# A change to a kernel

A Trainium2 kernel in raw Bass. Each change is traced through the code before it is run; then its result is given, and at the end why.

## The inputs

From the reference program:

~~~python
D_MODEL = 1024
BATCH = 1
SEQ = 1024
DEPTH = 1
CHUNK = 64
HEAD_DIM = 64
PLE_DIM = 256
EPS = 1e-6
A_HEADS = 8
A_KV_HEADS = 2
A_GROUP = A_HEADS // A_KV_HEADS
A_WINDOW = 128
A_BAND_CHUNKS = A_WINDOW // CHUNK
A_WIDTH = A_HEADS * HEAD_DIM
A_QKV = (A_HEADS + 2 * A_KV_HEADS) * HEAD_DIM
B_HEADS = 16
B_HEAD_DIM = 64
B_WIDTH = B_HEADS * B_HEAD_DIM
B_GROUPS = 2
B_STATE = 128
B_CONV = 4
B_XBC = B_WIDTH + 2 * B_GROUPS * B_STATE
B_IN = B_WIDTH + B_XBC + B_HEADS
C_HEADS = 8
C_WIDTH = C_HEADS * HEAD_DIM
C_LEFT_CHUNKS = 8
C_BAND_CHUNKS = C_LEFT_CHUNKS + 1
C_REL_FUTURE = CHUNK - 1
C_REL_PAST = 256
C_REL_SIZE = C_REL_FUTURE + C_REL_PAST + 1
C_QKV = 3 * C_WIDTH
MIX_WIDTH = A_WIDTH + B_WIDTH + C_WIDTH
IN_WIDTH = A_QKV + B_IN + C_QKV
PEER_HEADS = 8
PEER_KEYS = 128
PEER_EXPERTS = PEER_KEYS * PEER_KEYS
PEER_KEY_DIM = 256
PEER_TOPK = 16
PEER_TOKEN_BLOCK = 128
kernel_name = "hybrid_stream_swa_ssd_chunkrel_peer"
~~~

The reference program's inputs, by name, type and shape:

~~~text
x: float32 [1, 1024, 1024]
p: float32 [1, 1, 1024, 256]
mix_norm: float32 [1, 1024]
w_in: float32 [1, 1024, 4880]
a_q_norm: float32 [1, 64]
a_k_norm: float32 [1, 64]
a_sinks: float32 [1, 8]
a_out_norm: float32 [1, 512]
b_conv_w: float32 [1, 4, 1536]
b_conv_b: float32 [1, 1536]
b_dt_bias: float32 [1, 16]
b_a_log: float32 [1, 16]
b_d: float32 [1, 16]
b_out_norm: float32 [1, 1024]
c_q_norm: float32 [1, 64]
c_k_norm: float32 [1, 64]
c_rel_bias: float32 [1, 8, 320]
c_out_norm: float32 [1, 512]
w_out: float32 [1, 2048, 1024]
ffn_norm: float32 [1, 1024]
peer_w_query: float32 [1, 1024, 2048]
peer_sub_keys: float32 [1, 8, 2, 128, 128]
peer_u: float32 [1, 16384, 1024]
peer_v: float32 [1, 16384, 1024]
ple_norm: float32 [1, 1024]
ple_w_gate: float32 [1, 1024, 1024]
ple_w_proj: float32 [1, 256, 1024]
~~~

## The kernel

This version passes the check below. Parts that the changes do not touch are left out, as marked.

~~~python
from contextlib import ExitStack
import numpy as np
import concourse.bass as bass
from concourse import mybir
F32 = mybir.dt.float32
U32 = mybir.dt.uint32
ALU = mybir.AluOpType
ACT = mybir.ActivationFunctionType
AX = mybir.AxisListType
P = 128
SEQ, D = 1024, 1024
TILES = SEQ // P
DCH = D // P
CHUNK, HD = 64, 64
EPS = 1e-6
NEG = -1e30
A_HEADS, A_KV = 8, 2
A_WIDTH, A_QKV = 512, 768
A_PAIRS = A_HEADS // 2
B_WIDTH, B_HEADS, B_GROUPS, B_CONV = 1024, 16, 2, 4
B_HALF = B_WIDTH // B_GROUPS
B_XBC = 1536
XCH = B_XBC // P
B_IN = 2576
C_HEADS, C_WIDTH, C_BAND = 8, 512, 5
C_KEYS = C_BAND * P
C_NEAR = 3 * P
C_FAR = C_KEYS - C_NEAR
REL_PAST, REL_SIZE = 256, 320
PLE = 256
PH, PK, PKD, TOPK = 8, 128, 256, 16
KK = PH * TOPK
GT = 2
GROUPS = TILES // GT
NG = GT * P
RW, UNIT, WCH = 3, 512, 4
RU, RV, Q = 7, 9, 4
STEPS = P // Q
MORE_U, MORE_V = 4, 4
KEPT = 2
GROW_U, GROW_V = 749, 711
EDGE = 4
# ... lines 43 to 49 stand in the diff
BEHIND = PART + LAG
SLOTS = SEQ + BEHIND
LAST = TILES - 1
CLASSES = 4
CLASS = P // CLASSES
CLASS_ROWS = PART // CLASSES
QUARTER = D // Q
QUERY_UNITS = 4
LATER = dict(PE=0, ACT=0, DVE=0, SP=0)
PROJECTED = ("aq", "ck", "cq", "cv")
U_AKV, U_P, U_X, U_Z, U_O, U_Q, UNITS = 0, 1, 9, 15, 19, 27, 35
KEPT_QUERY = 4
KEPT_BLOCKS = (U_O + 4, U_O + 5, U_O + 6, U_O + 7, U_Q + 1, U_O, U_O + 1)
KEPT_WITH = {U_O + 5: U_O + 4, U_O + 1: U_O}
U_HOMES = (3, 5)
CONSTS = dict(mix_gain=DCH, ffn_gain=DCH, out_gain=16, ple_gain=DCH, qk_gain=4, sink=A_HEADS, rows=3 * B_HEADS, taps=XCH * B_CONV, conv_bias=XCH,
              dt_weights=DCH * B_HEADS)
class Chain:
    def __init__(self, eng, sem):
        self.eng, self.sem, self.n = eng, sem, 0
    def link(self, ins):
        self.n += 1
        ins.then_inc(self.sem, 1)
        self.eng.wait_ge(self.sem, self.n)
def blend(*lists):
    at = [((i + 0.5) / len(steps), n, i) for n, steps in enumerate(lists) for i in range(len(steps))]
    return [lists[n][i] for _, n, i in sorted(at)]
def half_of(half):
    return slice(half * 512, (half + 1) * 512)
def tiles_of(g):
    return range(g * GT, g * GT + GT)
def c_items(g, half):
    return [(half * 4 + i, t) for i in range(4) for t in tiles_of(g)]
def c_keys(t):
    return range(max(0, t - C_BAND + 1), t + 1)
def c_units(g, half):
    units = [[]]
    for n, (_, t) in enumerate(c_items(g, half)):
        for k in c_keys(t):
            if len(units[-1]) == 4 or (units[-1] and n - units[-1][0][0] > 1):
                units.append([])
            units[-1].append((n, k))
    return units
def a_steps(g):
    pairs = [(t, p) for t in tiles_of(g) for p in range(A_PAIRS)]
    out = [("a_s", *pairs[0]), ("a_s", *pairs[1]), ("a_t", *pairs[0])]
    for i, (t, p) in enumerate(pairs):
        if i + 2 < len(pairs):
            out.append(("a_s", *pairs[i + 2]))
        if p == A_PAIRS - 1:
            out.append(("a_e", t))
        out.append(("a_v", t, p))
        if p == A_PAIRS - 1:
            out.append(("a_o", t))
        if i + 1 < len(pairs):
            out.append(("a_t", *pairs[i + 1]))
    return out
def project(g, unit):
    return [("p", g, unit, half) for half in range(2)]
def projected_steps(g):
    turn = lambda kind: [("c_turn", t, kind) for t in tiles_of(g)]
    (aq0, aq1), (ck0, ck1), (cq0, cq1), (cv0, cv1) = (project(g, unit) for unit in PROJECTED)
    sums = lambda unit: ("p_sum", g, unit)
    norm = lambda kind: ("hnorm", g, kind)
    if g:
        return ([("p", g, "akv", 1), aq0, sums("akv"), aq1, ck0, sums("aq"), ("root", g, "a"), ck1, norm("a"), sums("ck"), ("root", g, "ck"), cq0]
                + [("a_k", g)] + [("a_turn", t) for t in tiles_of(g)] + [norm("ck"), cq1] + turn("ck")
                + [cv0, sums("cq"), ("root", g, "cq"), cv1, norm("cq")])
    return ([("p", g, "akv", 1), aq0, sums("akv"), aq1, ck0, sums("aq"), ("root", g, "a"), norm("a"), ck1] + [("a_k", g)]
            + [("a_turn", t) for t in tiles_of(g)] + [sums("ck"), ("root", g, "ck"), norm("ck"), cq0, cq1] + turn("ck")
            + [cv0, sums("cq"), ("root", g, "cq"), norm("cq"), cv1] + turn("cq"))
def c_steps(g):
    out = []
    for half in range(2):
        items, units = c_items(g, half), c_units(g, half)
        ahead = 3
        out += [("c_s", g, half, n) for n in range(ahead)]
        for u, parts in enumerate(units):
            out.append(("c_u", g, half, u))
            for n, k in parts:
# ... lines 130 to 132 left out
            if u:
                out.append(("c_v", g, half, u - 1))
        out += [("c_v", g, half, len(units) - 1), ("c_o", g, half)]
    return out
def x_steps(g):
    between = {0: [("dt_soft", g)], 1: [("dt_end", g)], 3: [("cs", g)]} if g else {1: [("cs", g)]}
    out = [("dt", g)] if g else [("dt", g), ("dt_soft", g), ("dt_end", g)]
    for c in range(XCH):
        out.append(("x", g, c))
        out += between.get(c, [])
        if c:
            out.append(("x_conv", g, c - 1))
    return out + [("x_conv", g, XCH - 1)]
def scan_steps(t):
    halves = lambda kind: [(kind, t, c) for c in range(B_GROUPS)]
    sums = [("b_seg", t)] if t < GT else [("b_seg", t, i) for i in range(SEG_PARTS)]
    return sums + halves("b_turn") + [("b_cb", t)] + halves("b_off") + halves("b_diag") + halves("b_state")
def o_order(g):
    if g:
        return [(c, part) for c in range(2) for part in range(4)]
    return [(c, first + i) for first in (0, 2) for c in range(2) for i in range(2)]
def o_steps(g):
    if g == 0:
        return []
    return [("o", g, c, part) for c, part in o_order(g)[:6]]
def own_o(t, *parts):
    steps = [("o1", t, c, part) for c, part in parts or o_order(t // GT)[6 if t >= GT else 0:]]
    if t >= GT:
        return steps
    return [st for step in steps for st in [step] + [("o_add", *step[1:3])] * (step[3] == 3)]
def query_steps(g, units):
    out = []
    for u in units:
        if g and u == 0:
            first, second = ([("p1", t, u, half) for half in range(2)] for t in tiles_of(g))
            even, odd = tiles_of(g)
            out += first[:1] + [("n2_t", even, 1), ("n2", even, 1), ("o_add", odd, 1)] + second[:1] + [("n2_t", odd, 1), ("hold", even), ("n2", odd, 1)] + first[1:] + second[1:]
        else:
            out += project(g, f"q{u}")
        if u == QUERY_UNITS - 2 and g + 1 < GROUPS:
            out = out[:-2] + [("n1", g + 1)] + out[-2:]
        if u == QUERY_UNITS - 1 and g + 1 < GROUPS:
            out = out[:-2] + [("n1_r", g + 1)] + out[-2:]
        out += [(st, t, u) for st in ("q_t", "q_s") for t in tiles_of(g)]
    return out
def front_steps(g):
    out = [] if g else [("n1", g), ("n1_r", g)]
    out += [("n1_t", t, half) for t in tiles_of(g) for half in range(2)]
    a = a_steps(g)
    if g:
        a = a[:3] + [("c_turn", t, "cq") for t in tiles_of(g)] + a[3:]
    out += projected_steps(g) + blend(a, x_steps(g))
    silu, bias = [("x_silu", g)], [("c_bias", g, 0), ("c_bias", g, 1)]
    c, o = c_steps(g), o_steps(g)
    z = [("zh", g, u, half) for u in range(2) for half in range(2)] if g else [("z", t, u) for u in range(2) for t in tiles_of(g)]
    first, second = (scan_steps(t) for t in tiles_of(g))
    gates = [("z_gate", t) for t in tiles_of(g)]
    turned = [[("y_t", "b", t, half) for half in range(2)] for t in tiles_of(g)]
    mixed = [("y_t", which, t, 0) for which in "ac" for t in tiles_of(g)]
    if g == 0:
        beside = blend([[step] for step in c[2:]], [silu + z[1:2], first[:1] + z[2:3]])
        out += bias + c[:2] + z[:1] + [step for steps in beside for step in steps] + first[1:5] + [("y_n", g)] + first[5:6] + z[3:] + mixed
        out += first[6:] + [("z_silu", g)] + gates[:1] + second[1:3] + [("b_n", 0, 1)] + second[3:4] + second[:1]
        blocks, halves = own_o(0), turned_norm(0)
        out += blocks[:1] + turned[0] + second[4:6] + blocks[1:8] + halves[:1] + blocks[8:]
    else:
        out += silu + bias + c + [("y_n", g)] + z + first[:SEG_PARTS] + mixed + first[SEG_PARTS:] + second + [("z_silu", g)] + gates + [("b_n", g * GT, GT)]
        out += o[:2] + turned[0] + turned[1] + o[2:5] + [("o_add", t, 0) for t in tiles_of(g)] + o[5:]
        first, second = (own_o(t) for t in tiles_of(g))
        out += first + [("n2_t", t, 0) for t in tiles_of(g)] + second[:1] + [("o_add", g * GT, 1)] + second[1:]
    return out
def query_of(t, u):
    return [("p1", t, u, half) for half in range(2)], [("q_t", t, u), ("q_s", t, u)]
def turned_norm(t):
    return [("n2_t", t, half) for half in range(2)]
def first_tile():
    first, first_keys = query_of(0, 0)
    second, second_keys = query_of(0, 1)
    tops = [[("top", k, i) for i in range(6)] for k in range(2)]
    scan = scan_steps(1)[6:]
# ... lines 213 to 225 stand in the diff
def norm_no(t):
    return t if t < GT else GT - 1 + t // GT
PACE = dict(n1=0.2, n1_r=0.2, n1_t=1.2, p=4.7, a_k=0.7, a_turn=1.2, c_turn=1.2, a_s=0.9, a_t=1.2, a_v=0.9, c_s=1.2, c_u=1.2, c_v=0.9, x=3.7,
            dt=1.8, cs=0.4, z=4.7, zh=4.7, y_n=9.0, b_seg=1.4, b_turn=1.2, b_cb=1.0, b_off=4.0, b_diag=3.5, b_state=0.6, y_t=1.2, b_n=12.0, o=4.7, n2=4.0, o1=1.8, p1=1.8,
            n2_t=1.2, q_t=1.2, q_s=1.2)
def slot_steps(n):
    t, h, s = n // KK, n // TOPK % PH, n % TOPK
    out = [("slot", n)]
    k, at = divmod(n - TOP_AT, TOPK)
    k += 2
    if 2 <= k < TILES * PH and 0 <= at <= 10 and at % 2 == 0:
        out.append(("top", k, at // 2))
    if 2 <= k < TILES * PH and at == 15:
        out.append(("g_exp", k))
    if 2 <= k - 1 < TILES * PH and at == 4:
        out.append(("g_norm", k - 1))
    if n == 1:
        out.append(("g_norm", 1))
    if t < LAST and h == 6 and s == 8 and through_hbm(t + 1):
        out.append(("un_in", t + 1))
    if n < SEQ and n % PART == PART - 1:
        out.append(("gelu", n // PART))
    if t < LAST and h == PH - 1 and s == TOPK - 1:
        out.append(("un", t + 1))
    if PART < n <= SEQ + 3 and n % PART == 3:
        out.append(("weigh", n // PART - 1))
    done = n - P - BEHIND
    if done % P == 0 and done >= 0:
        out.append(("add", done // P))
    out += class_steps(n)
    row = n + 3 - BEHIND
    if 0 <= row < SEQ and row % (EDGE * Q) == 0:
        out.append(("spread", row // (EDGE * Q)))
    return out
def gate_steps(t):
    return [("g_in", t), ("g_root", t), ("g_p", t), ("g_t", t, 0), ("g_t", t, 1), ("g_mm", t, 0), ("g_mm", t, 1), ("g_sig", t),
            ("g_ple", t, 0), ("g_ple", t, 1), ("g_out", t)]
def class_steps(n):
    out, done = [], n - BEHIND - (SEQ - PART) + 1
    e, row = divmod(done, CLASS_ROWS)
    if done == 0:
        out += [("l_made",), ("l_base",)]
    if done > 0 and row == 0:
        ahead = e - 2
        if ahead >= 0:
            out += [("l_mm", ahead, 1)]
        out += [("l_sum", e - 1)]
        if ahead >= 0:
            out += [("l_sig", ahead), ("l_out", ahead)]
        out += [("l_turn", e - 1)]
    if e > 0 and row == CLASS_ROWS // 2:
        out += [("l_mm", e - 1, 0)]
    if e == CLASSES:
        out += [("l_mm", e - 1, 0), ("l_mm", e - 1, 1), ("l_sig", e - 1), ("l_out", e - 1)]
    return out
def class_of_step(t, c):
    begun = (c - (STEPS - PART // Q)) * Q
    return divmod(begun, CLASS_ROWS) if t == LAST and begun >= 0 else (None, 0)
FRONT_SPANS = [(26, 237), (237, 489), (489, 741)]
GATE_AT = [748 + 37 * t for t in range(LAST)]
def slot_time(n):
    full = BEHIND
    return 1.3 * min(n, full) + 2.6 * max(0, n - full)
def before_slots():
    return front_steps(0) + first_tile()
def beside_slots():
    todo = {}
    def put(n, step):
        todo.setdefault(n, []).append(step)
    late = query_steps(0, [2, 3])
    for n, steps in zip(SECOND_AT, second_tile()):
        for step in steps:
            put(n, step)
    for i, step in enumerate(late):
        put(18 + 8 * i // len(late), step)
    for g, (begin, end) in zip(range(1, GROUPS), FRONT_SPANS):
        steps = front_steps(g) + query_steps(g, range(QUERY_UNITS))
        cost = np.cumsum([PACE.get(st[0], 0.2) for st in steps])
        n, first, last = begin, slot_time(begin), slot_time(end)
        for step, c in zip(steps, cost):
            while n < end - 1 and slot_time(n + 1) < first + (last - first) * c / cost[-1]:
# ... lines 307 to 327 left out
def by_scalar(kind, t, which=None):
# ... lines 329 to 333 left out
class Bank:
    def __init__(self, place, before, waits, begin, done):
        self.place, self.n, self.waits, self.begin, self.done = place, before, waits, begin, done
class BankPlan:
    def __init__(self):
        self.filled, self.copied, self.banks, self.used = {}, {}, {}, {}
        self.last, self.held, self.turn = {}, {}, 0
    def take(self, key, pool, width, copies, counted=True, hold=False):
        free = [b for b in pool if b not in self.held.values()]
        places = [(b,) for b in free] if width == 1 else [(b, b + 1) for b in free if b % 2 == 0 and b + 1 in free]
        place = min(places, key=lambda banks: (max(self.used.get(b, -1) for b in banks), banks))
        name = "b" + "".join(str(b) for b in place)
        waits = sorted({self.last[b] for b in place if b in self.last})
        begin = self.copied.get(name, 0)
        self.banks[key] = Bank(name, self.filled.get(name, 0), waits, begin, begin + copies)
        self.filled[name] = self.filled.get(name, 0) + counted
        self.copied[name] = begin + copies
        self.turn += 1
        for b in place:
# ... lines 353 to 360 left out
def plan_banks():
    plan = BankPlan()
    copies_of = dict(akv=3, aq=2, ck=2, cq=2, cv=1)
    singles = dict(n1_t=1, a_k=GT, a_turn=1, c_turn=1, a_t=1, c_u=1, x=3, z=1, dt=1, b_turn=2, b_cb=2, b_off=1, b_diag=1,
                   b_state=1, y_t=1, n2_t=1, q_t=1, q_s=1, rows=1, w_turn=1, g_p=1, g_t=1)
# ... lines 366 to 370 left out
    for n, step in order:
# ... lines 372 to 428 left out
        elif kind in singles:
            t = at[1] if kind == "y_t" else at[0]
            plan.take(step, pool, 1, 4 if kind in ("n1_t", "y_t", "n2_t", "g_t") and by_scalar(kind, t, at[0] if kind == "y_t" else None) else singles[kind] + (step == ("g_p", LAST)))
# ... lines 432 to 442 left out
class Trunk:
    def __init__(self, nc, ctx, io):
# ... lines 445 to 448 left out
        self.bank = plan.banks
# ... lines 450 to 456 left out
        self.place = {f"b{b}": self.ps[:, b, :] for b in range(8)}
        self.place.update({f"b{b}{b + 1}": two(b) for b in range(0, 8, 2)})
# ... lines 459 to 473 left out
        self.v_ring = sb("v_ring", [P, RV, D])
# ... lines 475 to 589 left out
        self.after = dram("after", (SEQ, D))
# ... lines 591 to 605 left out
        for g in range(GROUPS):
            t = g * GT + GT - 1
            ends = ([("p", g, "akv", 1)] + [("p", g, unit, half) for unit in PROJECTED for half in range(2)]
                    + [("x", g, 2 * j + 1) for j in range(6)] + [("zh", g, u, half) if g else ("z", t, u) for u in range(2) for half in range(2)]
                    + o_steps(g) + [step for step in own_o(t) if step[0] == "o1"]
# ... lines 611 to 615 left out
        used = sorted({b.place for b in self.bank.values()})
        self.filled = {p: sem(f"filled_{p}") for p in used}
# ... lines 618 to 705 left out
def sync_program(nc, sp, k, io):
# ... lines 707 to 710 left out
    def filled(key):
        b = k.bank[key]
        sp.wait_ge(k.filled[b.place], b.n + 1)
    def copied(key):
        b = k.bank[key]
        sp.wait_ge(k.copied[b.place], b.done)
# ... lines 717 to 761 left out
    def before_out(g):
        if g:
            copied(("y_t", "b", g * GT + GT - 1, 1))
# ... lines 765 to 814 left out
    for step in whole_program(LATER["SP"]):
# ... lines 816 to 837 left out
            seg_rows(0)
            seg_rows(1)
        elif step == ("y_n", 0):
            before_out(0)
            load_kept(U_O + 4)
            load_kept(U_O + 5)
        elif step == ("b_diag", 0, 1):
            filled(step)
            load_kept(U_O + 6)
        elif step == ("x", 0, 8):
            load_kept(U_O)
        elif step == ("x", 0, 10):
            load_kept(U_O + 1)
        elif step == ("x", 0, 9):
            load_kept(U_O + 7)
        elif step == ("x", 0, 11):
            load_kept(U_Q + 1)
        elif kind == "y_t" and at[0] == "b" and at[1] >= GT and at[1] % GT == GT - 1 and at[2]:
            before_out(at[1] // GT)
        elif kind == "n2" and (at[0] + at[1]) % GT == 0:
            keep_tiles(at[0] // GT)
        elif kind == "un_in":
            stream_in(*at)
        elif kind == "add" and at[0] < LAST - KEPT:
            sp.wait_ge(k.sum_full, at[0] + 1)
            sp.dma_start(rows(k.after, at[0]), k.tile_io[:, at[0] % 2, :]).then_inc(k.after_out, 16)
        elif kind == "g_load":
            gate_weights()
        elif kind == "g_in":
            gate_tile(*at)
        elif kind == "g_out":
            store(*at)
        elif kind == "l_out":
            store_class(*at)
        for turn in k.block_end.get(step, ()):
            if turn + RW < len(k.in_ring):
                load_block(turn + RW)
    sp.wait_ge(k.stored, 16 * (LAST + CLASSES * Q))
def gpsimd_program(nc, pool, k, io):
    fill = Chain(pool, k.consts_made)
    fill.link(nc.gpsimd.memset(k.ident[:], 0.0))
    fill.link(nc.gpsimd.memset(k.eps[:], EPS))
    fill.link(nc.gpsimd.affine_select(out=k.ident[:], in_=k.ident[:], compare_op=ALU.not_equal, fill=1.0, base=0,
                                      pattern=[[-1, P]], channel_multiplier=1))
    fill.link(nc.gpsimd.memset(k.tri[:], 1.0))
    fill.link(nc.gpsimd.affine_select(out=k.tri[:], in_=k.tri[:], compare_op=ALU.is_ge, fill=0.0, base=0,
                                      pattern=[[1, P]], channel_multiplier=-1))
    fill.link(nc.gpsimd.memset(k.ones[:], 1.0))
    nc.gpsimd.iota(k.dist[:], pattern=[[-1, 2 * P]], base=P, channel_multiplier=1,
                   allow_small_or_imprecise_dtypes=True).then_inc(k.a_dist, 1)
    nc.gpsimd.memset(k.hist[:], 0.0).then_inc(k.zeroed, 1)
    nc.gpsimd.memset(k.state[:], 0.0).then_inc(k.zeroed, 1)
    nc.gpsimd.memset(k.spread[:], 0.0).then_inc(k.zeroed, 1)
    nc.gpsimd.memset(k.neg, -NEG).then_inc(k.ext_made, 1)
    nc.gpsimd.iota(k.steps16[:], pattern=[[1, TOPK]], base=0, channel_multiplier=0,
                   allow_small_or_imprecise_dtypes=True).then_inc(k.steps_made, 1)
    def front_gone():
        pool.wait_ge(k.tile_held, GROUPS - 1)
        pool.wait_ge(k.h_out, 16 * (GROUPS - 1))
        for lt in range(GT):
            b = k.bank["q_s", LAST - GT + 1 + lt, QUERY_UNITS - 1]
            pool.wait_ge(k.copied[b.place], b.done)
    def gather_u(n):
        t, j = divmod(n, KK)
        if n % TOPK == 0:
            pool.wait_ge(k.idx_full, n // TOPK + 1)
        if n == U_HOMES[0]:
            pool.wait_ge(k.w_free, k.half_no["o1", 1, 1, 0] + 1)
        if n == GROW_U:
            front_gone()
        if n >= GROW_U + MORE_U:
            pool.wait_ge(k.u_free, n - RU - MORE_U + 1)
        elif RU <= n < GROW_U:
            pool.wait_ge(k.u_free, n - RU + 1)
        row, here, _ = k.u_slot(n)
        nc.gpsimd.indirect_dma_start(row, None, io["peer_u"][0],
                                     bass.IndirectOffsetOnAxis(ap=k.idx_u[:, t % 2, j:j + 1], axis=0)).then_inc(here, 16)
    def gather_v(n):
        m, r = divmod(n, PART)
        column = r % Q * (PART // Q) + r // Q
# ... lines 918 to 923 stand in the diff
        if n >= GROW_V + MORE_V:
            pool.wait_ge(k.v_free, (n - RV - MORE_V) // Q + 1)
        elif RV <= n < GROW_V:
            pool.wait_ge(k.v_free, (n - RV) // Q + 1)
        row, here, _ = k.v_slot(n)
        nc.gpsimd.indirect_dma_start(row, None, io["peer_v"][0],
                                     bass.IndirectOffsetOnAxis(ap=k.idx_v[:, m % 2, column:column + 1], axis=0)).then_inc(here, 16)
    for kind, *at in whole_program(0):
        if kind == "slot":
            if at[0] < SEQ:
                gather_u(at[0])
            for row in v_rows(at[0]):
                gather_v(row)
def scalar_program(nc, act, k):
    chain = Chain(act, k.act_link)
    act_fn = nc.scalar.activation
    def filled(key):
        b = k.bank[key]
        act.wait_ge(k.filled[b.place], b.n + 1)
        return b, k.place[b.place], k.copied[b.place]
    def copied(key):
        b = k.bank[key]
        act.wait_ge(k.copied[b.place], b.done)
    def root(mean, width):
        return act_fn(mean, mean, ACT.Sqrt, bias=k.eps[:, 0:1], scale=1.0 / width)
    def n1(g):
        if g >= 2:
            act.wait_ge(k.tile_held, g - 1)
            act.wait_ge(k.h_out, 16 * (g - 1))
        if g == 0:
            chain.link(act_fn(k.ms[:, 0:1], k.eps[:], ACT.Sqrt, bias=k.eps[:, 0:1], scale=1.0))
        for lt in range(GT):
            act.wait_ge(k.x_here[lt], 16 * (g + 1))
            mean = k.ms[:, lt:lt + 1]
            chain.link(act_fn(k.xn[:, lt, :], k.x_in[:, lt, :], ACT.Square, accum_out=mean))
            root(mean, D).then_inc(k.n1_root, 1)
    def n1_scale(g):
        for lt in range(GT):
            act.wait_ge(k.n1_rs, GT * g + lt + 1)
            act_fn(k.xn[:, lt, :], k.x_in[:, lt, :], ACT.Copy, scale=k.ms[:, lt:lt + 1]).then_inc(k.xn_full, 1)
    def a_bias(g):
        if g == 0:
            act.wait_ge(k.a_dist, 2)
        act.wait_ge(k.xn_full, GT * (g + 1))
        for i in range(A_HEADS):
            slope = float(np.float32(2.0 ** (-8.0 * (i + 1) / A_HEADS)))
            act_fn(k.a_bias[:, i, :], k.dist[:], ACT.Copy, scale=slope).then_inc(k.a_bias_full, 1)
    def squares(g, unit, lt, src, n, copied_):
        o = k.sq_no[g, unit, lt]
        if o >= 2:
            act.wait_ge(k.sq_sum, o - 1)
        act_fn(k.sq[:, o % 2, 0:n], src, ACT.Square).then_inc(copied_, 1)
    def project(g, unit, half):
        if half == 0:
            return
        for lt, t in enumerate(tiles_of(g)):
            _, ps, copied_ = filled(("p", g, unit, lt))
            if unit == "akv":
                squares(g, unit, lt, ps[:, 0:P], P, copied_)
                act_fn(k.kn_a[:, lt, :], ps[:, 0:P], ACT.Copy).then_inc(copied_, 1)
                act_fn(k.v_a[:, t % 3, :], ps[:, P:2 * P], ACT.Copy).then_inc(copied_, 1)
            elif unit == "aq":
                squares(g, unit, lt, ps, UNIT, copied_)
                act_fn(k.qn_a[:, lt].rearrange("p a s d -> p s a d"), ps.rearrange("p (s a d) -> p s a d", s=2, d=HD),
                       ACT.Copy).then_inc(copied_, 1)
            elif unit == "cv":
                act_fn(k.v_c[:, t % 6, :], ps, ACT.Copy).then_inc(copied_, 1)
            elif unit in ("ck", "cq"):
                squares(g, unit, lt, ps, UNIT, copied_)
                act_fn(k.cn[:, "kq".index(unit[1]), lt, :], ps, ACT.Copy).then_inc(copied_, 1)
            else:
                scaled_query(t, ps, copied_)
    def scaled_query(t, ps, copied_):
        act.wait_ge(k.n2_rs, t + 1)
        act_fn(k.q[:, t % GT, :], ps, ACT.Copy, scale=k.rs[:, t:t + 1]).then_inc(copied_, 1)
    def first_query(t, u, half):
        if half:
            _, ps, copied_ = filled(("p", t // GT, f"q{u}", t % GT))
            scaled_query(t, ps, copied_)
    def head_roots(g, kind):
        last = k.sq_no[g, "aq" if kind == "a" else kind, GT - 1]
# ... lines 1005 to 1126 left out
    def b_turn(t, c):
        b, ps, copied_ = filled(("b_turn", t, c))
        copied(("y_t", "b", t - GT, 1))
# ... lines 1130 to 1156 left out
    def n2(t, n):
# ... lines 1158 to 1175 left out
    def g_exp(kk):
# ... lines 1177 to 1203 left out
    def y_t(which, t, half):
        at = dict(a=0, b=4 + 4 * half, c=12)[which]
        copy_scaled(("y_t", which, t, half), k.yT[:, at:at + 4, t % GT * P:(t % GT + 1) * P], k.out_gain[:, at:at + 4])
# ... lines 1207 to 1253 left out
    def class_sigmoid(e):
        act.wait_ge(k.late_mm, e + 1)
        act.wait_ge(k.late_rs_full, e + 1)
        mixed = k.place[k.bank["l_mm", 0, 0].place][:, e * QUARTER:(e + 1) * QUARTER]
# ... lines 1258 to 1263 left out
    for step in whole_program(LATER["ACT"]):
# ... lines 1265 to 1321 left out
        elif kind == "n2":
            n2(*at)
# ... lines 1324 to 1331 left out
        elif kind == "g_exp":
            g_exp(*at)
# ... lines 1334 to 1337 left out
        elif kind == "y_t" and by_scalar("y_t", at[1], at[0]):
            y_t(*at)
# ... lines 1340 to 1361 left out
def vector_program(nc, dve, k):
# ... lines 1363 to 1368 left out
    def filled(key):
        b = k.bank[key]
        dve.wait_ge(k.filled[b.place], b.n + 1)
        return b, k.place[b.place], k.copied[b.place]
    def copied(key):
        b = k.bank[key]
        dve.wait_ge(k.copied[b.place], b.done)
# ... lines 1376 to 1407 left out
    def square_sums(g, unit):
        for lt in range(GT):
            b = k.bank["p", g, unit, lt]
            at, n = dict(akv=(lt * 10 + 8, 2), aq=(lt * 10, 8), ck=(20 + lt * 8, 8), cq=(36 + lt * 8, 8))[unit]
            dve.wait_ge(k.copied[b.place], b.begin + 1)
# ... lines 1413 to 1450 left out
    def a_o(t):
# ... lines 1452 to 1458 left out
        b = k.bank["a_out", t]
        tt(heads(k.y_a[:, lt, :]), heads(k.place[b.place]), spread_heads(total, A_HEADS), ALU.mult).then_inc(k.copied[b.place], 1)
# ... lines 1461 to 1475 left out
    def c_o(g, half):
# ... lines 1477 to 1480 left out
        b = k.bank["c_out", g, half]
        for lt in range(GT):
            ins = tt(heads(k.y_c[:, lt, half * 256:(half + 1) * 256]), heads(k.place[b.place][:, lt * 256:(lt + 1) * 256]),
                     spread_heads(k.c_sum[:, lt, half * 4:half * 4 + 4], 4), ALU.mult)
            ins.then_inc(k.copied[b.place], 1)
# ... lines 1486 to 1564 left out
    def y_t(which, t, half):
        _, ps, copied_ = filled(("y_t", which, t, half))
# ... lines 1567 to 1575 left out
    def n2(t, n):
# ... lines 1577 to 1588 left out
    def top(kk, step):
# ... lines 1590 to 1620 left out
        else:
            par, at = kk // PH % 2, kk % PH * TOPK
            if kk >= 2 * PH:
                b = k.bank["rows", (kk - 2 * PH) // 2]
                dve.wait_ge(k.filled[b.place], b.n + 1)
# ... lines 1626 to 1635 left out
    def keep_un(t):
# ... lines 1637 to 1642 left out
        else:
            dve.wait_ge(k.row_gain_in, 16)
            for place, count in k.un_before:
                dve.wait_ge(k.copied[place], count)
# ... lines 1647 to 1656 left out
    def weigh(m):
        dve.wait_ge(k.gelu_full, m + 1)
        dve.wait_ge(k.gates_full, 2 * (m + 1))
        if m >= PARTS:
            b = k.bank["w_turn", m - PARTS]
            dve.wait_ge(k.filled[b.place], b.n + 1)
        t, part = m // PARTS, slice(m % PARTS * PART, (m % PARTS + 1) * PART)
        tt(k.weights[:, part], k.dots[:, t % 2, part], k.gates[:, t % 2, part], ALU.mult).then_inc(k.weights_full, 1)
    def add_values(t):
# ... lines 1666 to 1672 left out
        place = k.sum_of(t) if t >= LAST - KEPT else k.tile_io[:, t % 2, :]
        tt(place, k.acc_ps, k.tile_io[:, t % 2, :], ALU.add).then_inc(k.sum_full, 1)
# ... lines 1675 to 1685 left out
        for half in range(2):
# ... lines 1687 to 1692 left out
        for half in range(2):
# ... lines 1694 to 1700 left out
    def class_out(e):
# ... lines 1702 to 1704 left out
        chain.link(tt(gate, k.place[k.bank["l_ple",].place][:, e * QUARTER:(e + 1) * QUARTER], gate, ALU.mult))
# ... lines 1706 to 1716 left out
    for step in whole_program(LATER["DVE"]):
# ... lines 1718 to 1771 left out
        elif kind == "y_t" and not by_scalar("y_t", at[1], at[0]):
            y_t(*at)
# ... lines 1774 to 1776 left out
        elif kind == "n2":
            n2(*at)
# ... lines 1779 to 1810 left out
def tensor_program(nc, pe, k):
# ... lines 1812 to 1814 left out
    def open_(key):
        b = k.bank[key]
        for place, count in b.waits:
            pe.wait_ge(k.copied[place], count)
        return again(key)
    def again(key):
        b = k.bank[key]
        return k.place[b.place], k.filled[b.place]
    def copied(key):
        b = k.bank[key]
        pe.wait_ge(k.copied[b.place], b.done)
# ... lines 1826 to 1837 left out
        ps, filled = open_(("n1_t", t, half))
# ... lines 1839 to 1881 left out
        ps, filled = open_(("a_k", g))
# ... lines 1883 to 1888 left out
        ps, filled = open_(("a_turn", t))
# ... lines 1890 to 1894 left out
        ps, filled = open_(("c_turn", t, kind))
# ... lines 1896 to 1904 left out
        ps, filled = open_(("a_s", t, p))
# ... lines 1906 to 1914 left out
        ps, filled = open_(("a_t", t, p))
# ... lines 1916 to 1931 left out
    def y_t(which, t, half):
# ... lines 1933 to 1939 left out
        ps, filled = open_(("y_t", which, t, half))
# ... lines 1941 to 1947 left out
        ps, filled = open_(("c_s", g, half, no))
# ... lines 1949 to 1952 left out
    def c_u(g, half, u):
        parts, items = c_units(g, half)[u], c_items(g, half)
        first = (g * 2 + half) * 8
        pe.wait_ge(k.c_p_full, first + parts[-1][0] + 1)
        ps, filled = open_(("c_u", g, half, u))
        for j, (n, kt) in enumerate(parts):
            at = (kt - c_keys(items[n][1])[0]) * P
            last = turn(ps[:, j * P:(j + 1) * P], k.c_logits_of(first + n)[:, at:at + P], ident)
# ... lines 1961 to 1977 left out
        ps, filled = open_(("x", g, c))
# ... lines 1979 to 1984 left out
        ps, filled = open_(("dt", g))
# ... lines 1986 to 1992 left out
        ps, filled = open_(("cs", g))
# ... lines 1994 to 1999 left out
        ps, filled = open_(("b_seg", t, i))
# ... lines 2001 to 2007 left out
        ps, filled = open_(("b_turn", t, c))
# ... lines 2009 to 2012 left out
        ps, filled = open_(("b_cb", t))
# ... lines 2014 to 2025 left out
        ps, filled = open_(("b_off", t, c))
# ... lines 2027 to 2029 left out
        ps, filled = open_(("b_diag", t, c))
# ... lines 2031 to 2037 left out
        ps, filled = open_(("b_state", t, c))
# ... lines 2039 to 2041 left out
        ps, filled = open_(("z", t, u))
# ... lines 2043 to 2055 left out
    def o(g, c, part):
        w = block(g, U_O + o_order(g).index((c, part)))
        if c == 0:
            for t in tiles_of(g):
                copied(("y_t", *(("a", t, 0), ("c", t, 0), ("b", t, 0), ("b", t, 1))[part]))
# ... lines 2061 to 2068 left out
    def own_part(t, c, part):
        w = block(t // GT, U_O + o_order(t // GT).index((c, part)))
        if c == 0:
            copied(("y_t", *(("a", t, 0), ("c", t, 0), ("b", t, 0), ("b", t, 1))[part]))
        ps, filled = again(("o", t // GT, c, t % GT)) if part else open_(("o", t // GT, c, t % GT))
# ... lines 2074 to 2081 left out
        ps, filled = open_(("n2_t", t, half))
# ... lines 2083 to 2088 left out
        ps, filled = open_(("q_t", t, u))
# ... lines 2090 to 2095 left out
        ps, filled = open_(("q_s", t, u))
# ... lines 2097 to 2106 left out
        ps, filled = open_(("rows", m))
# ... lines 2108 to 2110 left out
        ps, filled = open_(("w_turn", m))
        turn_part(ps, k.weights[:, m % PARTS * PART:(m % PARTS + 1) * PART]).then_inc(filled, 1)
    def values(t, c):
# ... lines 2114 to 2120 left out
        if c == 0:
            if t:
                pe.wait_ge(k.sum_full, t)
            else:
                for place, count in k.acc_before:
                    pe.wait_ge(k.copied[place], count)
# ... lines 2127 to 2129 left out
        for half in range(2):
# ... lines 2131 to 2138 left out
        ps, filled = open_(("g_p", t))
# ... lines 2140 to 2147 left out
        ps, filled = open_(("g_t", t, half))
# ... lines 2149 to 2157 left out
        ps, filled = again(("g_mm", t))
# ... lines 2159 to 2169 left out
        ps, filled = again(("g_ple", t))
# ... lines 2171 to 2223 left out
    for step in whole_program(LATER["PE"]):
# ... lines 2225 to 2243 left out
        elif kind == "y_t":
            y_t(*at)
# ... lines 2246 to 2326 left out
def weight_blocks(w_in, w_out, w_query):
# ... lines 2328 to 2331 left out
    blocks = [laid(w_in[:, A_WIDTH:A_QKV])]
    for at in [0, c0 + C_WIDTH, c0, c0 + 2 * C_WIDTH]:
        blocks += halves(w_in, at)
    blocks += [laid(w_in[:, x0 + 2 * P * j:x0 + 2 * P * (j + 1)]) for j in range(6)]
    for j in range(2):
        blocks += halves(w_in, z0 + UNIT * j)
    for c in range(2):
        blocks += [laid(w_out[first * P:first * P + rows, c * UNIT:(c + 1) * UNIT]) for first in (0, 12, 4, 8)]
    for u in range(QUERY_UNITS):
        blocks += halves(w_query, u * UNIT)
    return np.ascontiguousarray(np.stack(blocks)), laid(w_in[:, x0 + B_XBC:x0 + B_XBC + B_HEADS])
# ... lines 2343 to 2365 left out
~~~

## The check

Each version is built for the chip and then run in the instruction-level simulator with its race detector on. The run must end, and the outputs must be finite and agree with the reference within bounds. A version can fail by a data race, a semaphore race, a deadlock, NaN or inf, wrong values, a read of memory that it has not written, or a refusal by the build. The simulator fills memory that was never written with NaN and refuses most reads of bytes that still belong to an earlier tile.

## Change 1, to the kernel above

~~~diff
--- before.py
+++ after.py
@@ -43,7 +43,7 @@
 LAG = 12
 TOP_AT = 10
 FIRST_V = 8
-SECOND_AT = (0, 3, 4, 6, 7, 8, 9)
+SECOND_AT = (1, 2, 3, 4, 5, 6, 7, 8, 9, 10)
 PART = 2 * TOPK
 SEG_PARTS = 4
 PARTS = KK // PART
@@ -213,13 +213,13 @@
     out = first[:1] + turned_norm(0)[1:] + [("n2", 0, 1)] + first[1:] + [("un", 0)]
     out += scan[:1] + first_keys[:1] + scan[1:2] + first_keys[1:] + scan[2:] + [("z_gate", 1)] + own_o(1, (0, 0), (0, 1), (1, 0), (1, 1))
     out += tops[0][:3] + [("b_n", 1, 1)] + tops[0][3:] + [("g_exp", 0)] + tops[1] + [("g_norm", 0)]
-    out += [("y_t", "b", 1, half) for half in range(2)] + second[:1] + own_o(1, (0, 2)) + second[1:] + own_o(1, (0, 3))
-    return out + second_keys[:1] + own_o(1, (1, 2)) + second_keys[1:] + [("g_exp", 1)]
+    return out + second + second_keys + [("g_exp", 1)]
 def second_tile():
     first, first_keys = query_of(1, 0)
     second, second_keys = query_of(1, 1)
-    last = own_o(1, (1, 3))
-    return [last[:1], last[1:], turned_norm(1) + [("n2", 1, 1)] + first, first_keys[:1] + second[:1], first_keys[1:],
+    turned = [("y_t", "b", 1, half) for half in range(2)]
+    blocks = own_o(1, (0, 2), (0, 3), (1, 2), (1, 3))
+    return [turned + blocks[:1], blocks[1:2], blocks[3:5], blocks[2:3], blocks[5:], turned_norm(1) + [("n2", 1, 1)] + first, first_keys[:1] + second[:1], first_keys[1:],
             second[1:], second_keys]
 def through_hbm(t):
     return t >= GT and t % GT > 0
@@ -918,6 +918,9 @@
         if r == 0:
             b = k.bank["rows", m]
             pool.wait_ge(k.copied[b.place], b.done)
+        if n == 0:
+            b = k.bank["o", 0, 1, GT - 1]
+            pool.wait_ge(k.filled[b.place], b.n + 1)
         if n == KEPT_QUERY:
             b = k.bank["p", 0, "q0", GT - 1]
             pool.wait_ge(k.filled[b.place], b.n + 1)
~~~

### Trace

1. Hunks in order.
- `SECOND_AT` goes from seven slots to ten, 1 to 10.
- `first_tile` loses `("y_t", "b", 1, half)`, the o1 parts (0,2), (0,3), (1,2) and their `o_add`. It ends in `second + second_keys + [("g_exp", 1)]`.
- `second_tile` gains those steps, which touch yT, the banks `("o", 0, c, 1)` and the kept weight blocks.
- `gather_v` gains, at n == 0, a wait on `filled` of bank `("o", 0, 1, GT - 1)`.

2. Is any step lost or doubled? `own_o(1, ...)` has t < GT, so each part 3 is followed by `("o_add", *step[1:3])`. The list is blocks[0]=o1(0,2), [1]=o1(0,3), [2]=o_add(1,0), [3]=o1(1,2), [4]=o1(1,3), [5]=o_add(1,1). The return takes [:1], [1:2], [3:5], [2:3], [5:], so each appears once. Ten lists meet ten entries in `zip(SECOND_AT, second_tile())`, and nothing is truncated.

3. The placement is:
- slot 1: y_t b of both halves, o1(0,2)
- slot 2: o1(0,3)
- slot 3: o1(1,2), o1(1,3)
- slot 4: o_add(1,0)
- slot 5: o_add(1,1)
- slot 6: n2_t twice, n2, and the two p1 of query 0
- slot 7: q_t(1,0) and one p1 of query 1
- slot 8: q_s(1,0)
- slot 9: the other p1
- slot 10: q_t and q_s of query 1

4. Does o1 read yT before it is made? Part 2 with c=0 is `("b", t, 0)` and part 3 is `("b", t, 1)` in `copied(("y_t", *...))`. Both y_t steps stand before blocks[:1]. Parts (1,2) and (1,3) come later on PE, after it passed the c=0 waits. `b_n` for tile 1 stays in `first_tile`, ahead of the turns. The operands are therefore in order.

5. Is the accumulation broken? The banks open at part 0, `again(...) if part else open_(...)`, still in `first_tile`. Parts 2 and 3 follow in order for each c. The old text already held both o banks across `second[:1]`; now both stay held through `second`, `second_keys` and into the slots. `take` excludes held banks, and banks are replanned from the program. The release line is left out. The two banks were simultaneously held before, so the count of held banks does not grow, only its duration. Other takes in that stretch are single-bank p, q_t, q_s and y_t and perhaps rows, against eight banks less whatever is reserved.

6. Does swapping o_add(1,0) behind o1(1,1,3) upset counts? PE fills c=0 then c=1, and the adds drain c=0 then c=1. The order among o1 steps and among o_add steps is as before, and each `filled`/`copied` belongs to its place. Both adds precede n2_t(1,·) and n2(1,1) at slot 6. Any chained count by (t, c) keeps its sequence.

7. Weight blocks. `o_order(0)` gives (0,0), (0,1), (1,0), (1,1), (0,2), (0,3), (1,2), (1,3), so U_O+4 to U_O+7 are exactly the moved parts and all are in `KEPT_BLOCKS`. They stay resident while the gathers begin. Which buffers hold them is left out. `U_HOMES` and the wait at n == U_HOMES[0] point to U_O and U_O+1 as the ones in the u ring. Their readers, o1(1,0,0) and o1(1,0,1), precede o1(1,1,0), which `half_no["o1", 1, 1, 0] + 1` names, and none of the three moved. Of the others, some may fall to the v ring.

8. Can a v gather overwrite any of U_O+4 to U_O+7 before PE has read it? Earlier only `copied` of `("rows", 0)` stood before row 0, and the last o1 ran at slot 0. Now the last ends at slot 3, and the new wait asks for `filled[b.place] >= b.n + 1` on the c=1 bank of tile 1. That value is reached by o1(1,1,3), the final part, if the increment is on the last part, as the count per bank requires. The Trainium skill, on TensorE, states that matmuls start and complete in program order, so this also covers (0,2), (0,3) and (1,2). Later v rows follow on the same Pool queue. The hazard is closed by that wait.

9. U_Q+1 is read by `p1(1, 0, 1)`, now at slot 6 instead of 4. `if n == KEPT_QUERY` waits on `("p", 0, "q0", GT - 1)`, keyed to the matmul and not to a slot. It still covers the read.

10. Can these waits close a cycle? Pool runs `gather_u(at[0])`, then `v_rows(at[0])`. The body of `v_rows` is left out, but `FIRST_V = 8` suggests row 0 at slot 8, after gather_u(8) is issued. The o1 steps need DVE or ACT y_t at slot 1, hence at most u rows 0 and 1. gather_u(7) needs u_free 1 and gather_u(8) needs 2, both behind rows already fetched. Row 4 needs slot 6 on PE, DVE and ACT, hence u rows up to 6, again issued by then. A cycle would need row 0 gathered before u row 3, or row 4 before u row 6, which the constant argues against.

11. `k.q[:, 1]`: `scaled_query` for query 1 writes it after `filled` of its p bank. The second half is at slot 9 on PE, behind q_t(1,0) at slot 7, and matmuls complete in order, so q_t has read. `n2_rs >= 2` comes from slot 6. For tile 0, `first_keys` still precedes `second` in `first_tile`.

12. Do late keys starve top? `TOP_AT = 10` starts k=2, tile 0 unit 1, whose q_s ends `first_tile`. k=8, the first of tile 1, starts at n = 10 + 6*16 = 106, far past slot 10. The `late` queries begin at 18, after slot 10, so `k.q` order holds.

13. Could slot scratch alias y_b or yT, now live until slot 3? Groups 1 to 3 run y_t b and o1 between slots 26 and 741, beside the same slot work. These buffers must already be separate from it. The remaining aliases are in left-out allocations. b_turn's `copied(("y_t", "b", t - GT, 1))` for t=3 lies past slot 26, behind slot 1.

14. SP: `block_end` is keyed by step, and the ring's ends keep their order: the o1 steps of tile 1, then the q0 and q1 ends of tile 1. The kept blocks were loaded earlier, at x and b_diag steps. `keep_tiles` hangs on n2(1,1), which follows both adds.

15. Weighing: no step is lost, and order within each bank and ring is kept. The riskiest new access is the v gather over the kept output blocks, closed by the added `pool.wait_ge(k.filled[b.place], b.n + 1)` at n == 0. What remains open is the unseen `v_rows` position (deadlock) and bank planning. The forecast is a pass.

Verdict before the run: it passes the check (chance of passing: 80 in 100).

### Result

The version passed the check.

## Why change 1 passed

A near version failed with a data race:

~~~text
RaceCondition: Single-core race (core 0)
WRITE(v_ring) without proper synchronization with prior op READ(v_ring) which is PE instruction #610, but this WRITE is only synchronized with PE instructions through #605. The current op is SDMA packets on SWDGE queue 0 (qPoolDynamic) engines 0,1,2,3,4,5,6,7,8,9,10,11,12,13,14,15 (#9 on engine 0).
Prior Instruction I-20592 :  PE Matmult wait:S[kept_block25_in]>=16 out=[dt.float32@ps_set+512:[[4096, 128], [1, 512]]] in=[dt.float32@v_ring_set:[[9216, 128], [1, 512]], dt.float32@front_set+9344:[[26118, 128], [1, 128]]] start_tensor_calc=False stop_tensor_calc=False tile_size=(128, 128) tile_position=(0, 0) 
[cut]
~~~

From that version to this one:

~~~diff
--- before.py
+++ after.py
@@ -919,4 +919,7 @@
             b = k.bank["rows", m]
             pool.wait_ge(k.copied[b.place], b.done)
+        if n == 0:
+            b = k.bank["o", 0, 1, GT - 1]
+            pool.wait_ge(k.filled[b.place], b.n + 1)
         if n == KEPT_QUERY:
             b = k.bank["p", 0, "q0", GT - 1]
~~~

The change moves the readers of the kept output blocks `U_O + 4` to `U_O + 7` for tile 1 later: three of them leave `first_tile` for the slots, and the last, o1(1,1,3), moves from slot 0 to slot 3. `blocks[3:5]`, which is o1(1,1,2) and o1(1,1,3), now runs at slot 3. Before row 0, `gather_v` otherwise waits only for `copied` of `("rows", 0)`, and the message shows that without the new wait the write is not ordered after the matmul it names.

The near version differs only in the missing `if n == 0:` wait. Its message names a SWDGE write to `v_ring` against PE instruction #610, while the write is ordered only through PE #605. The matmul waits on `kept_block25_in`. Block 25 is `U_O + 6`, and `o_order(0)[6]` is (1, 2), so the reader is likely o1(1,1,2) and the write likely v row 0. The message prints neither the step nor the row.

The added wait on `("o", 0, 1, GT - 1)` asks for the fill of tile 1's c=1 bank. Its last part is o1(1,1,3), later on PE than the parts (0,2), (0,3) and (1,2). The TensorE page says matmuls start and complete in program order, so one count covers all four blocks. Later rows stand behind row 0 on the Pool queue. The rule is that a gather into the ring must be ordered after every read of the old bytes; the message itself states it.

The old kernel had its last o1 at slot 0. What ordered that read before row 0 is not shown.

On a chip. No chip run of this version is shown, and a pass in the simulator leaves that open.

The trace in hindsight. The forecast was right, and step 8 decided it by the cause that the near run confirms.

Step 14 is false: "The kept blocks were loaded earlier, at x and b_diag steps". `load_kept(U_O + 4)` and `load_kept(U_O + 5)` stand under `step == ("y_n", 0)`. Step 12 is false in "whose q_s ends `first_tile`": the list ends in `("g_exp", 1)`.

Step 7's guess that some of the others fall to the v ring is confirmed for block 25. Step 8 assumed that `filled` rises on the last part, whose lines are left out; the pass agrees. Steps 5 and 10 rested on the unseen bank release and `v_rows`, and step 13 on unseen allocations. The pass settles them for the simulator.

To carry over. When readers of weights parked in a gather ring are moved later, check that every gather over those bytes is ordered after the last of those readers, as by a wait on something that reader or a later matmul increments. On TensorE, one wait on the last matmul also covers the earlier ones.
